# A change to a kernel

A Trainium2 kernel in Tile. Each change is traced through the code before it is run; then its result is given, and at the end why.

## The reference

~~~python
import jax, jax.numpy as jnp
from jax import lax
import numpy as np
D_MODEL = 1024
BATCH = 1
SEQ = 2048
DEPTH = 1
D_MIX = D_MODEL
HEAD_DIM = 64
ATTN_WIDTH = D_MIX // 2
ATTN_HEADS = ATTN_WIDTH // HEAD_DIM
CONV_DIM = D_MIX - ATTN_WIDTH
CONV_GROUPS = 8
CONV_K = 3
D_FF = 2816
BLOCK_Q = 128
EPS = 1e-6
N_MOD = 6
IN_SPLITS = (ATTN_WIDTH, 2 * ATTN_WIDTH, 3 * ATTN_WIDTH, 3 * ATTN_WIDTH + ATTN_HEADS,
             3 * ATTN_WIDTH + ATTN_HEADS + CONV_DIM, 3 * ATTN_WIDTH + ATTN_HEADS + 2 * CONV_DIM)
D_IN = 3 * ATTN_WIDTH + ATTN_HEADS + 3 * CONV_DIM
kernel_name = "hymba_fox_shortconv_convffn_adaln"
def rmsnorm(x, g):
    xf = x.astype(jnp.float32)
    xf = xf * lax.rsqrt(jnp.mean(xf * xf, axis=-1, keepdims=True) + EPS)
    return (xf * g.astype(jnp.float32)).astype(x.dtype)
def causal_dwconv(u, w):
    s = u.shape[1]
    up = jnp.pad(u, ((0, 0), (CONV_K - 1, 0), (0, 0)))
    y = w[0] * up[:, 0:s]
    for k in range(1, CONV_K):
        y = y + w[k] * up[:, k:k + s]
    return y
def forgetting_attention(q, k, v, logf):
    b, s, h, dh = q.shape
    fcum = jnp.cumsum(logf, axis=1)
    fcum = jnp.transpose(fcum, (0, 2, 1))
    scale = 1.0 / np.sqrt(dh)
    outs = []
    for i in range(s // BLOCK_Q):
        q0, q1 = i * BLOCK_Q, (i + 1) * BLOCK_Q
        qb = q[:, q0:q1]
        kb = k[:, :q1]
        vb = v[:, :q1]
        logits = jnp.einsum('bqhd,bkhd->bhqk', qb, kb).astype(jnp.float32) * scale
        logits = logits + fcum[:, :, q0:q1, None] - fcum[:, :, None, :q1]
        q_pos = q0 + jnp.arange(BLOCK_Q)
        k_pos = jnp.arange(q1)
        causal = k_pos[None, :] <= q_pos[:, None]
        logits = jnp.where(causal[None, None], logits, -jnp.inf)
        p = jax.nn.softmax(logits, axis=-1).astype(v.dtype)
        outs.append(jnp.einsum('bhqk,bkhd->bqhd', p, vb))
    return jnp.concatenate(outs, axis=1)
def hybrid_layer(x, c_act, w_ada, b_ada, norm1_g, w_in, b_forget, q_norm_g, k_norm_g,
                 conv_mix_w, w_out, norm2_g, w_up, ffn_conv_w, w_down):
    b, s, _ = x.shape
    mod = (c_act @ w_ada + b_ada)[:, None, :]
    sh1, sc1, g1, sh2, sc2, g2 = jnp.split(mod, N_MOD, axis=-1)
    h = rmsnorm(x, norm1_g) * (1 + sc1) + sh1
    proj = h @ w_in
    q, k, v, fg, xin, bg, cg = jnp.split(proj, IN_SPLITS, axis=-1)
    q = rmsnorm(q.reshape(b, s, ATTN_HEADS, HEAD_DIM), q_norm_g)
    k = rmsnorm(k.reshape(b, s, ATTN_HEADS, HEAD_DIM), k_norm_g)
    v = v.reshape(b, s, ATTN_HEADS, HEAD_DIM)
    logf = jax.nn.log_sigmoid((fg + b_forget).astype(jnp.float32))
    attn = forgetting_attention(q, k, v, logf).reshape(b, s, ATTN_WIDTH)
    conv = bg * causal_dwconv(cg * xin, conv_mix_w)
    mixed = jnp.concatenate([attn, conv], axis=-1)
    x = x + g1 * (mixed @ w_out)
    h2 = rmsnorm(x, norm2_g) * (1 + sc2) + sh2
    u = causal_dwconv(h2 @ w_up, ffn_conv_w)
    u_gate, u_val = jnp.split(u, 2, axis=-1)
    y = (jax.nn.silu(u_gate) * u_val) @ w_down
    return x + g2 * y
def setup_inputs(seed: int = 0) -> dict:
    key = jax.random.key(seed)
    ks = jax.random.split(key, 16)
    f32 = jnp.float32
    nrm = lambda k, shape, std: jax.random.normal(k, shape, f32) * std
    return {
        "x": nrm(ks[0], (BATCH, SEQ, D_MODEL), 1.0),
        "c": nrm(ks[1], (BATCH, D_MODEL), 1.0),
        "w_ada": nrm(ks[2], (DEPTH, D_MODEL, N_MOD * D_MODEL), 0.5 * D_MODEL ** -0.5),
        "b_ada": nrm(ks[3], (DEPTH, N_MOD * D_MODEL), 0.02),
        "norm1_g": 1.0 + nrm(ks[4], (DEPTH, D_MODEL), 0.02),
        "w_in": nrm(ks[5], (DEPTH, D_MODEL, D_IN), D_MODEL ** -0.5),
        "b_forget": jax.random.uniform(ks[6], (DEPTH, ATTN_HEADS), f32, 1.0, 4.0),
        "q_norm_g": 1.0 + nrm(ks[7], (DEPTH, HEAD_DIM), 0.02),
        "k_norm_g": 1.0 + nrm(ks[8], (DEPTH, HEAD_DIM), 0.02),
        "conv_mix_w": nrm(ks[9], (DEPTH, CONV_K, CONV_DIM), CONV_K ** -0.5),
        "w_out": nrm(ks[10], (DEPTH, D_MIX, D_MODEL), D_MIX ** -0.5),
        "norm2_g": 1.0 + nrm(ks[11], (DEPTH, D_MODEL), 0.02),
        "w_up": nrm(ks[12], (DEPTH, D_MODEL, 2 * D_FF), D_MODEL ** -0.5),
        "ffn_conv_w": nrm(ks[13], (DEPTH, CONV_K, 2 * D_FF), CONV_K ** -0.5),
        "w_down": nrm(ks[14], (DEPTH, D_FF, D_MODEL), D_FF ** -0.5),
    }
def reference(x, c, w_ada, b_ada, norm1_g, w_in, b_forget, q_norm_g, k_norm_g,
              conv_mix_w, w_out, norm2_g, w_up, ffn_conv_w, w_down):
    c_act = jax.nn.silu(c)
    for l in range(DEPTH):
        x = hybrid_layer(x, c_act, w_ada[l], b_ada[l], norm1_g[l], w_in[l], b_forget[l],
                         q_norm_g[l], k_norm_g[l], conv_mix_w[l], w_out[l], norm2_g[l],
                         w_up[l], ffn_conv_w[l], w_down[l])
    return x
_drawn_inputs = setup_inputs
def setup_inputs(seed=0):
    import zlib
    import numpy as np
    out = dict(_drawn_inputs(seed))
    spreads = {}
    factors = {'norm1_g': 6.038,
     'q_norm_g': 200.0,
     'k_norm_g': 200.0,
     'norm2_g': 63.172,
     'b_forget': 57.136}
    for name, (base, spread) in spreads.items():
        noise = np.random.default_rng([zlib.crc32(name.encode()), seed]).standard_normal(out[name].shape)
        drawn = base * np.exp(spread * noise) if base else spread * noise
        out[name] = __import__('jax').numpy.asarray(drawn.astype(out[name].dtype))
    for name, factor in factors.items():
        out[name] = (out[name] * factor).astype(out[name].dtype)
    return out
~~~

## The kernel

This version passes the check below. Parts that the changes do not touch are left out, as marked.

~~~python
from contextlib import ExitStack
from itertools import chain
import concourse.bass as bass
import concourse.tile as tile
from concourse import mybir
from concourse.masks import make_identity
from concourse._compat import with_exitstack
F32 = mybir.dt.float32
F32R = mybir.dt.float32r
F16 = mybir.dt.float16
BF16 = mybir.dt.bfloat16
I32 = mybir.dt.int32
# ... lines 13 to 17 left out
P = 128
S = 2048
D = 1024
H = 8
# ... lines 22 to 25 left out
NT = S // P
# ... lines 27 to 60 left out
):
# ... lines 62 to 76 left out
    nf_sc = dram.tile([H, S], F32, name="nf_sc")
# ... lines 78 to 106 left out
    bf_b = const.tile([P, H], F32, name="bf_b")
    fg = const.tile([P, H, NT], F32, name="fg")
# ... lines 109 to 115 left out
        yield V.tensor_scalar(b, v.bitcast(I32), 1, None, op0=ALU.logical_shift_right)
# ... lines 117 to 128 left out
    def mm3(acc, ah, al, bh, bl, first, last, pin=True):
        for a, b, st, sp in ((ah, bh, first, False), (ah, bl, False, False), (al, bh, False, last)):
            ins = T.matmul(acc, lhsT=a, rhs=b, start=st, stop=sp)
            if pin:
                K(ins)
    st = ExitStack()
    end = ctx.enter_context(ExitStack())
    with ExitStack() as ph:
        wpool = ph.enter_context(tc.tile_pool(name="wpool", bufs=8))
        ps_t = ph.enter_context(tc.tile_pool(name="ps_t", bufs=2, space=PSUM))
        ps_m = ph.enter_context(tc.tile_pool(name="ps_m", bufs=6, space=PSUM))
# ... lines 140 to 173 left out
        def weight_group(srcs, shape, tag, at_once=1):
# ... lines 175 to 179 left out
            def steps():
# ... lines 181 to 190 left out
                next(chain)
                yield
                yield
                next(chain, None)
# ... lines 195 to 209 left out
        def conv_group(j):
            return weight_group(
                [
                    w_in[hf * 512 : (hf + 1) * 512, col + j * P : col + (j + 1) * P].rearrange("(k p) n -> p k n", p=P)
                    for col in (3 * AW + H, 3 * AW + H + 2 * CD, 3 * AW + H + CD) for hf in range(2)
# ... lines 215 to 217 left out
        with ExitStack() as pa:
# ... lines 219 to 233 left out
            hf0 = [ha.tile([P, 512], F32, name=f"hf{k}") for k in range(KD)]
# ... lines 235 to 254 left out
            def modulation(j, other=()):
# ... lines 256 to 263 left out
                raw = wpool.tile([P, LINES], F32, tag="wr", name="wvr")[:, 0 : AW + H]
                rv.append(raw)
                nc.sync.dma_start(raw, w_in[j * P : (j + 1) * P, 2 * AW : 3 * AW + H])
                acc = [wap_pool.tile([P, 2 * P], F32, tag=f"mo{e}", name="acc", bufs=2) for e in range(2)]
                for k in range(KD):
                    a = acc[k % 2]
# ... lines 270 to 279 left out
                for s in range(2):
                    for e in range(2):
                        K(T.matmul(
                            pmod[:, s : s + 1], lhsT=acc[e][:, s * P : (s + 1) * P], rhs=ones[:, 0:1], start=e == 0, stop=e == 1
# ... lines 284 to 289 left out
                hi, lo = [wpool.tile([P, LINES], F32R, tag=t, name=t)[:, 0 : AW + H] for t in ("wh", "wl")]
                A.activation(hi, raw, AF.Copy)
                V.tensor_tensor(lo, raw, hi.bitcast(F32), op=ALU.subtract)
                weigh(raw, AW + H, wsum[:, j : j + 1])
# ... lines 294 to 308 left out
            def transpose_in(ch, k):
# ... lines 310 to 312 left out
                hf32 = ap.tile([P, 512], F32, tag="hf", name="hf32", bufs=2) if ch else hf0[k]
# ... lines 314 to 320 left out
            def value_products(pv, ch, t, k):
                ah, al = [h[:, t * P : (t + 1) * P] for h in ((h_hi[k][ch], h_lo[k][ch]) if ch else h0[k])]
                for n in range(2):
                    bh, bl = [w[:, n * 260 : (n + 1) * 260] for w in (wv16 if ch else wv)[k]]
                    mm3(pv[n][:, 0:260], ah, al, bh, bl, k == 0, k == KD - 1)
# ... lines 326 to 328 left out
            def first_scales():
# ... lines 330 to 338 left out
                next(chain)
                yield
                next(chain, None)
# ... lines 342 to 345 left out
                for k in range(KD):
                    t = ap.tile([P, 2 * LINES], F16, tag="wv", name="wv16", bufs=8)
                    pair = t[:, 0 : AW + H], t[:, LINES : LINES + AW + H]
# ... lines 349 to 359 left out
            for k in range(KD + 2):
                if k < KD:
                    modulation(k, () if k else normalize(0))
                if 0 < k <= KD:
                    if k == KD:
                        next(first)
# ... lines 366 to 368 left out
                if k == KD - 1:
                    load_x(1)
                    load_x(2)
                    next(first)
                if k == KD:
                    norms = normalize(1)
                    next(norms)
                if k >= 2:
                    for t in range(3):
                        value_products(early[t], 0, t, k - 2)
                        if k == KD and t == 1:
                            next(first)
            wap.__exit__(None, None, None)
            alloc_h(ph.enter_context(tc.tile_pool(name="hb", bufs=1)), (0, 1))
            next(first)
# ... lines 384 to 393 left out
            for ch in range(4):
# ... lines 395 to 398 left out
                for t in range(4):
# ... lines 400 to 404 left out
                    else:
                        pv = [ps_m.tile([P, 512], F32, tag="mm", name="pv") for _ in range(2)]
                        for k in range(KD):
                            value_products(pv, ch, t, k)
                            if (i, k) == (3, 0):
                                next(first)
# ... lines 411 to 432 left out
                    if i >= 4:
                        next(group)
                    if i >= 12:
                        next(group)
# ... lines 437 to 445 left out
        bp = ph.enter_context(tc.tile_pool(name="bp", bufs=2))
# ... lines 447 to 468 left out
        blk = bp.tile([P, H, NT], F32, tag="s_", name="blk", bufs=1)
        G.affine_select(
            out=blk, in_=ones.rearrange("p (h t) -> p h t", h=H), pattern=[[-NT, H], [0, NT]],
            compare_op=ALU.is_ge, fill=0.0, base=0, channel_multiplier=1,
        )
        G.affine_select(
            out=blk, in_=blk, pattern=[[NT, H], [1, NT]], compare_op=ALU.is_gt, fill=0.0, base=0, channel_multiplier=-1,
        )
        G.affine_select(
            out=blk, in_=blk, pattern=[[NT, H], [0, NT]], compare_op=ALU.is_ge, fill=0.0, base=NT - 1,
# ... lines 479 to 528 left out
        def value_tile(i):
            vt = bp.tile([P, AW], F32, tag="tf", name="vt")
            nc.sync.dma_start(vt, v_sc[i * P : (i + 1) * P, :])
            def split():
                vo = bp.tile([P, H, P], F16, tag="th", name="vo")
# ... lines 534 to 547 left out
        def project(w, units, col, gain, dst_hi, dst_lo, hooks, lull, group):
# ... lines 549 to 563 left out
            for i in range(NT):
                ch, t = divmod(i, 4)
                acc = ps_m.tile([P, 512], F32, tag="mm", name="acc")
                for k in range(KD):
                    ah, al = h_hi[k][ch][:, t * P : (t + 1) * P], h_lo[k][ch][:, t * P : (t + 1) * P]
                    mm3(acc, ah, al, w[k][0], w[k][1], k == 0, k == KD - 1)
# ... lines 570 to 573 left out
                next(group)
                a3 = acc.rearrange("p (h d) -> p h d", d=DH)
                sq = bp.tile([P, 512], F32, tag="z", name="sq")
                A.activation(sq, acc, AF.Square)
                r = bp.tile([P, 16], F32, tag="r", name="r")[:, 0:H]
                V.tensor_reduce(r, sq.rearrange("p (h d) -> p h d", d=DH), axis=AX.X, op=ALU.add)
                V.tensor_scalar(r, r, 1.0 / DH, units[1], op0=ALU.mult, op1=ALU.add)
                rsqrt(bp, r, H, "rq")
                qn = bp.tile([P, H, DH], F32, tag="qn", name="qn", bufs=4)
                V.tensor_tensor(qn, a3, r.unsqueeze(2).broadcast_to([P, H, DH]), op=ALU.mult)
# ... lines 584 to 601 left out
        def modulate(col, q, wms):
            acc = bp.tile([P, 256], F32, tag="mo", name="mo", bufs=2)
            for k, wm in enumerate(wms):
                if k == 0:
                    V.tensor_scalar(acc, wm, cact[:, 0:1], None, op0=ALU.mult)
                else:
                    V.scalar_tensor_tensor(acc, wm, cact[:, k : k + 1], acc, op0=ALU.mult, op1=ALU.add)
            def columns():
                pm = ps_t.tile([P, 512], F32, tag="tr", name="pm")
                for u in range(2):
                    K(T.matmul(
                        pm[:, u : u + 1], lhsT=acc[:, u * P : (u + 1) * P], rhs=ones[:, 0:1], start=True, stop=True
# ... lines 614 to 622 left out
            def rows():
                o = (0 if col == 2 * D else D) + q * 256
                pm = ps_t.tile([P, 512], F32, tag="tr", name="pm")
                K(T.matmul(pm[:, 0:256], lhsT=ones, rhs=acc, start=True, stop=True))
# ... lines 627 to 747 left out
        for j in range(4):
# ... lines 749 to 753 left out
            for ch in range(4):
# ... lines 755 to 764 left out
                for name in ("x", "c", "b"):
                    pr[name] = ps_m.tile([P, 512], F32, tag="mm", name="pr")
                    for k in range(KD):
                        wh, wl = w[name][k // 4]
                        mm3(pr[name], wh[:, k % 4, :], wl[:, k % 4, :], h_hi[k][ch], h_lo[k][ch], k == 0, k == KD - 1)
# ... lines 770 to 773 left out
                    if j < 3:
                        next(convs[j + 1][2])
                    next(wsums)
# ... lines 777 to 788 left out
                elif j == 3:
                    next(scales)
# ... lines 791 to 800 left out
    fb = end.enter_context(tc.tile_pool(name="fb", bufs=1))
# ... lines 802 to 812 left out
    order = (4, 5, 6, 7, 0, 1, 2, 3)
    wo, kept, src, wps, mp = {}, {}, {}, {}, {}
    def load_out(n):
        hf, k = n // 8, order[n % 8]
        n0 = hf * 512
        wo[k, hf] = t = fb.tile([P, 512], F32, tag=f"wo{k}{hf}", name="wo")
        K(nc.sync.dma_start(t, w_out[k * P : (k + 1) * P, n0 : n0 + 512]))
        if n == 0:
            wo["junk"] = fb.tile([P, 1024], BF16, tag="src7", name="junk")
        return (
            lambda: K(G.tensor_tensor(t, t, gates[:, n0 : n0 + 512], op=ALU.mult)),
            lambda: K(A.activation(wo["junk"][:, 0:512], t, AF.Abs, accum_out=sums[:, n : n + 1])),
        )
    def out_scales(pool):
        K(V.tensor_reduce(om[:, 0:1], vmax, axis=AX.X, op=ALU.max))
        K(V.scalar_tensor_tensor(om[:, 0:1], vi, 32768.0, om[:, 0:1], op0=ALU.mult, op1=ALU.max))
        K(V.tensor_reduce(om[:, 1:2], sums, axis=AX.X, op=ALU.max))
        yield
        gm = rim[0:2, 22:24]
        pt = pool.tile([P, 512], F32, tag="x", name="pt")
        K(T.transpose(pt[0:2, 0:P], om, ident))
        top = rim[0:2, 24:25]
        K(V.tensor_reduce(top, pt[0:2, 0:P], axis=AX.X, op=ALU.max))
        K(V.tensor_tensor(gm, ident[0:2, 0:2], top.broadcast_to([2, 2]), op=ALU.mult))
        yield
        pt = pool.tile([P, 512], F32, tag="x", name="pt")
        K(T.matmul(pt[:, 0:2], lhsT=ones[0:2, :], rhs=gm, start=True, stop=True))
        s0, s1 = pt[:, 0:2], pt[:, 2:4]
        b0, b1 = s0.bitcast(I32), s1.bitcast(I32)
        K(V.tensor_scalar(s1, s0, 2.0**-40, 2.0**60, op0=ALU.max, op1=ALU.min))
        K(V.tensor_scalar(b0, b1, 0x7F800000, None, op0=ALU.bitwise_and))
        K(V.reciprocal(s1, s0))
        K(V.tensor_scalar(b0, b1, 0x7F800000, None, op0=ALU.bitwise_and))
        K(V.tensor_scalar(osc, s0, 16384.0, None, op0=ALU.mult))
        yield
        K(V.tensor_tensor(oinv, osc[:, 0:1], osc[:, 1:2], op=ALU.mult))
        K(V.reciprocal(oinv, oinv))
        yield
    def load_mixed(Q, i):
        k, cols = order[i], slice(Q * 512, (Q + 1) * 512)
        src[Q, k] = fb.tile([P, 512], F32, tag=f"src{i}", name="src")
        K(nc.sync.dma_start(src[Q, k], m_at[k][:, cols] if k < 4 else m_cv[k - 4][:, cols]))
    def scaled_pair(tile, raw, scale):
        hi, lo = tile[:, 0:512], tile[:, 512:1024]
        K(A.activation(hi, raw, AF.Copy, scale=scale))
        K(V.scalar_tensor_tensor(lo, raw, scale, hi, op0=ALU.mult, op1=ALU.subtract))
        return hi, lo
    def prepare(Q, hf, i):
        k = order[i]
        if Q == 0:
            if (hf, i // 2) not in wps:
                wps[hf, i // 2] = fq.tile([P, 2048], F16, tag=("hi", "lo")[hf], name="wp", bufs=4)
            n0 = i % 2 * 1024
            wps["k", k, hf] = scaled_pair(wps[hf, i // 2][:, n0 : n0 + 1024], wo[k, hf], osc[:, 1:2])
        if hf == 0:
            mp[Q, k] = scaled_pair(fb.tile([P, 1024], F16, tag=f"wo{k}{Q % 2}", name="mp"), src[Q, k], osc[:, 0:1])
            if Q < 3:
                load_mixed(Q + 1, i)
    def mixed(pool):
        todo = [(Q, hf, i) for Q in range(4) for hf in range(2) for i in range(8)]
        early = pool.tile([P, 4096], F16, tag="at", name="early")
        k = order[0]
        wps["k", k, 0] = scaled_pair(early[:, 0:1024], wo[k, 0], osc[:, 1:2])
        mp[0, k] = scaled_pair(early[:, 1024:2048], src[0, k], osc[:, 0:1])
        later = [*todo[1:6], todo[0], *todo[6:]]
        ready = 0
        yield
        for n, (Q, hf, i) in enumerate(todo):
            n0, k = hf * 512, order[i]
            rows = [slice((Q * 4 + t) * P, (Q * 4 + t + 1) * P) for t in range(4)]
            while ready < min(n + (2 if n < 6 else 3 if n < 14 else 5), 64):
                prepare(*later[ready])
                ready += 1
            if hf == 0 and i == 2:
                if Q < 3:
                    kept[Q] = [wide_temp()[:, 0:D] if Q == 1 else raw_tile() for _ in range(4)]
                    for xp, r in zip(kept[Q], rows):
                        K(nc.sync.dma_start(xp, x[r, :]))
            if Q == 3 and i == 2:
                kept[3] = [fb.tile([P, 512], F32, tag=f"src{4 * hf + t}", name="x_q") for t in range(4)]
                for xp, r in zip(kept[3], rows):
# ... lines 894 to 904 stand in the diff
                    K(V.scalar_tensor_tensor(xp, acc[t], oinv, xp, op0=ALU.mult, op1=ALU.add))
                    if Q == 3:
                        G.dma_start(x1_sc[Q * 4 + t][:, n0 : n0 + 512], xp)
                    elif hf:
                        G.dma_start(x1_sc[Q * 4 + t], kept[Q][t])
            yield
    with ExitStack() as ph:
        cs = ph.enter_context(tc.tile_pool(name="cs", bufs=6))
        cp = ph.enter_context(tc.tile_pool(name="cp", bufs=2))
        ps_s = st.enter_context(tc.tile_pool(name="ps_s", bufs=4, space=PSUM, side="right"))
        ps_x = ph.enter_context(tc.tile_pool(name="ps_x", bufs=3, space=PSUM))
        ps_o = ph.enter_context(tc.tile_pool(name="ps_o", bufs=1, space=PSUM))
        def load_values(pr):
            v16 = cp.tile([P, NT, 2, P], F16, tag="v16", name="v16")
            src = v16_sc[pr].rearrange("(t p) a d -> p t a d", p=P)
            return v16, [lambda t=t: nc.sync.dma_start(v16[:, t : t + 4], src[:, t : t + 4]) for t in range(0, NT, 4)]
        v16 = []
        tile, steps = load_values(0)
        for step in steps:
            step()
        v16.append(tile)
        ring = ps_o.tile([P, 512], F32, name="po").rearrange("p (a b d) -> p a b d", b=2, d=DH)
        rings = [ring[:, a] for a in range(4)]
        chunks = []
        heads = {0: head}
        for h in range(H):
            for u in range(NT // 2):
                rows = [], []
                for p, i in enumerate((NT - 1 - u, u)):
                    w = (i + 1) * P
                    for c0 in range(0, w, 512):
                        rows[p].append((h, u, p, i, c0, min(w - c0, 512), c0 + 512 >= w))
                for n in range(4):
                    chunks += [r[n] for r in rows if n < len(r)]
        products = []
        def product(g):
            if len(products) > g:
                return
            while len(products) < min(g + GROUP, len(chunks)):
                h, u, _, i, c0, cw, last = chunks[len(products)]
                kk, qh, ql, nf = heads[h]
                qt = slice(i * P, (i + 1) * P)
                ps = ps_s.tile([P, 512], F32, tag="s", name="ps")
                K(T.matmul(ps[:, 0:cw], lhsT=qh[:, qt], rhs=kk[:, c0 : c0 + cw], start=True, stop=False))
                K(T.matmul(ps[:, 0:cw], lhsT=ql[:, qt], rhs=kk[:, c0 : c0 + cw], start=False, stop=not last))
                if last:
                    K(T.matmul(ps[:, cw - P : cw], lhsT=ident_b, rhs=maskb, start=False, stop=True))
                products.append(ps)
        taken[0] = 0
        tops = [cs.tile([P, 2, 4], F32, name=f"top{u}", bufs=1) for u in range(NT // 2)]
        for top in tops:
            G.memset(top, -3.0e38)
        def scores(un):
            nf = heads[un["h"]][3]
            un["s"] = s_t = cs.tile([P, WU], F32, tag="s", name="s_t", bufs=3)
            mx = tops[un["u"]]
            if un["u"] % 2 == 0:
                un["ll"] = cs.tile([P, 4], F32, tag="l", name="l", bufs=6)
            else:
                un["ll"] = units[-2]["ll"]
            un["l"] = un["ll"][:, 2 * (un["u"] % 2) : 2 * (un["u"] % 2) + 2]
            un["parts"] = [(NT - 1 - un["u"], NT - un["u"], 0), (un["u"], un["u"] + 1, NT - un["u"])]
            while taken[0] < len(chunks) and chunks[taken[0]][:2] == (un["h"], un["u"]):
                _, _, p, i, c0, cw, last = chunks[taken[0]]
                o0 = p * (NT - un["u"]) * P
                product(taken[0] + LEAD)
                ps = products[taken[0]]
                products[taken[0]] = None
                taken[0] += 1
                g = c0 // 512
                K(V.tensor_tensor_reduce(
                    out=s_t[:, o0 + c0 : o0 + c0 + cw], in0=ps[:, 0:cw], in1=nf[:, c0 : c0 + cw], scale=1.0,
                    scalar=-3.0e38,
                    op0=ALU.add, op1=ALU.max, accum_out=mx[:, p, g : g + 1],
                ))
                yield
            un["mx"] = cs.tile([P, 2], F32, tag="mx", name="mx")
            K(V.tensor_reduce(un["mx"], mx, axis=AX.X, op=ALU.max))
        def weights(un):
            s_t = un["s"]
# ... lines 985 to 1021 left out
                yield
        def values(un):
            near, far = un["t"]
            h = un["h"]
            rings.append(rings.pop(0))
            po2 = rings[0]
            for p, (i, n, b0) in enumerate(un["parts"]):
                po = po2[:, p, :]
                for b in range(n):
                    g = b0 + b
                    t = near[:, :, g, :] if g < WB else far[:, :, g - WB, :]
                    v = v16[h // 2][:, b, h % 2, :]
                    vh, vl = v[:, 0:DH], v[:, DH:P]
                    K(T.matmul(po, lhsT=t[:, 0, :], rhs=vh, start=b == 0, stop=False))
                    K(T.matmul(po, lhsT=t[:, 0, :], rhs=vl, start=False, stop=False))
                    K(T.matmul(po, lhsT=t[:, 1, :], rhs=vh, start=False, stop=b == n - 1))
                    if b % 4 == 3:
                        yield
            u = un["u"]
            if u < 6:
                if u != 3:
                    yield
                divide(un)
        def divide(un):
            h, u, po2 = un["h"], un["u"], rings[0]
            o = un["at"][:, NT - 1 - u : u - 1 if u else None : 2 * u + 1 - NT, (h % 2) * DH : (h % 2 + 1) * DH]
            K(V.tensor_tensor(o, po2, un["l"].unsqueeze(2).broadcast_to([P, 2, DH]), op=ALU.mult))
        def divide_early(un):
            for _ in range(4):
                yield
            if un["u"] >= 6:
                divide(un)
        def store(at, pr, chs):
            for ch in chs:
                pt = ps_x.tile([P, 512], F32, tag="x", name="pt")
                for t in range(4):
                    K(T.transpose(pt[:, t * P : (t + 1) * P], at[:, ch * 4 + t, :], ident))
                if pr < 3:
                    tm = fb.tile([P, 512], F32, tag=f"src{ch}", name="tm")
                else:
                    tm = cp.tile([P, 1024], F32, tag="wide", name="tm", bufs=3)[:, 0:512]
                K(A.activation(tm, pt, AF.Copy, scale=vi))
                nc.sync.dma_start(m_at[pr][:, ch * 512 : (ch + 1) * 512], tm)
                yield
        units = []
        gate_slots = [8 * h + u for h in range(1, 7) for u in (0, 2, 7)][:16]
        slow = []
        gated = []
        nu = NT // 2
        for s in range(H * nu + 8):
            h, u = divmod(s, nu)
            run = []
            if h < H:
                if u == 0:
                    steps = [[] for _ in range(7)]
                    if h + 1 < H:
                        heads[h + 1], steps = load_head(h + 1)
                    if h % 2 and h + 1 < H:
                        tile, v_steps = load_values(h // 2 + 1)
                        v16.append(tile)
                        for n, step in enumerate(v_steps):
                            steps[3 + n].append(step)
                    if h % 2 == 0:
                        at = cp.tile([P, NT, P], F32, tag="at", name="at")
                else:
                    for step in steps[u - 1]:
                        step()
                units.append({"h": h, "u": u, "at": at})
            for back, stage in ((1, weights), (0, scores), (4, divide_early), (3, lows), (2, turn), (4, values)):
                if 0 <= s - back < H * nu:
                    run.append(stage(units[s - back]))
            if s >= 16 and s % 16 in (0, 4):
                slow.append(store(units[s - 5]["at"], (s - 16) // 16, (0, 3) if s % 16 == 0 else (1, 2)))
            if s in gate_slots:
                gated.append(load_out(gate_slots.index(s)))
            if (H - 1) * nu <= s < H * nu - 1:
                load_mixed(0, s - (H - 1) * nu)
            if s == 54:
                slow.append(out_scales(ps_x))
            if s == H * nu - 1:
                mix = mixed(cp)
            if s == H * nu:
                st.close()
                fq = end.enter_context(tc.tile_pool(name="fq", bufs=2, side="right"))
                ps_d = end.enter_context(tc.tile_pool(name="ps_d", bufs=4, space=PSUM, side="right"))
            n = 0
            while run or n < 3:
                run = [g for g in run if next(g, 1) is None]
# ... lines 1110 to 1123 stand in the diff
    with ExitStack() as ph:
        fp = ph.enter_context(tc.tile_pool(name="fp", bufs=1))
        ps_u = ph.enter_context(tc.tile_pool(name="ps_u", bufs=3, space=PSUM))
        ps_n = ph.enter_context(tc.tile_pool(name="ps_n", bufs=1, space=PSUM))
        def temp():
            return fp.tile([P, 512], F32, tag="t2", name="t2", bufs=NTEMP)
        def wide_temp():
            return fp.tile([P, 1040], F32, tag="w4", name="w4", bufs=5)[:, 0:1026]
        bt = {}
        def high(raw, hi):
            K(A.activation(hi, raw, AF.Copy))
        def low(raw, hi, lo):
            K(V.tensor_tensor(lo, raw, hi, op=ALU.subtract))
        def pair(name, k):
            both = fp.tile([P, 1024], F16, tag=f"{name}{k}", name=name)
            bt[name, k] = both[:, 0:512], both[:, 512:1024]
            return bt[name, k]
        diff = lambda o, a, b: K(V.tensor_tensor(o, a, b, op=ALU.subtract))
        xn = {}
        def columns(Q, k):
            pt = ps_n.tile([P, 512], F32, tag="n", name="pt")
            for t in range(4):
                K(T.transpose(pt[:, t * P : (t + 1) * P], xn[Q][t][:, k * P : (k + 1) * P], ident))
            h = temp()
            K(A.activation(h, pt, AF.Identity, bias=sh2[:, k : k + 1], scale=a2[:, k : k + 1]))
            return h
        part = {}
        def sum_of(i, y):
            junk = fp.tile([P, D], BF16, tag="t2", name="junk", bufs=NTEMP)
            K(A.activation(junk, y, AF.Abs, accum_out=part["rim"][:, i : i + 1]))
        def operand_scales():
            rim = part["rim"]
            m, gm, top, sc, inv = rim[:, 24:26], rim[0:2, 28:30], rim[0:2, 32:33], rim[:, 36:38], rim[:, 40:41]
            sum_of(NPAIR - 1, part["y"])
            yield
            yield
            K(V.tensor_reduce(m[:, 0:1], rim[:, 0:NPAIR], axis=AX.X, op=ALU.max))
            K(V.tensor_copy(m[:, 1:2], bf_b[:, 0:1]))
            yield
            yield
            pt = ps_n.tile([P, 512], F32, tag="n", name="pt")
            K(T.transpose(pt[0:2, 0:P], m, ident))
            yield
            K(V.tensor_reduce(top, pt[0:2, 0:P], axis=AX.X, op=ALU.max))
            K(V.tensor_scalar(gm, ident[0:2, 0:2], top, None, op0=ALU.mult))
            yield
            yield
            pt = ps_n.tile([P, 512], F32, tag="n", name="pt")
            K(T.matmul(pt[:, 0:2], lhsT=ones[0:2, :], rhs=gm, start=True, stop=True))
            yield
            bits = sc.bitcast(I32)
            K(V.tensor_scalar(sc, pt[:, 0:2], 2.0**-40, 2.0**60, op0=ALU.max, op1=ALU.min))
            K(V.tensor_scalar(bits, bits, 0x7F800000, None, op0=ALU.bitwise_and))
            K(V.reciprocal(sc, sc))
            yield
            K(V.tensor_scalar(bits, bits, 0x7F800000, None, op0=ALU.bitwise_and))
            K(V.tensor_scalar(sc, sc, 4096.0, None, op0=ALU.mult))
            K(V.tensor_tensor(inv, sc[:, 0:1], sc[:, 1:2], op=ALU.mult))
            K(V.reciprocal(inv, inv))
            yield
        def norm2(Q):
            if Q == 0:
                part["rim"] = fp.tile([P, 96], F32, name="rim2")
            ss = fp.tile([P, 16], F32, tag="ss", name="ss", bufs=2)[:, 0:4]
            xn[Q] = kept[Q]
            for t in range(4):
                junk = fp.tile([P, D], BF16, tag="t2", name="junk", bufs=NTEMP)
                K(A.activation(junk, xn[Q][t], AF.Square, accum_out=ss[:, t : t + 1]))
                if t % 2:
                    yield
            K(V.tensor_scalar(ss, ss, 1.0 / D, EPS, op0=ALU.mult, op1=ALU.add))
            for ins in rsqrt_steps(fp, ss, 4, "r"):
                K(ins)
            for t in range(4):
                K(V.tensor_scalar(xn[Q][t], xn[Q][t], ss[:, t : t + 1], None, op0=ALU.mult))
                if t % 2:
                    yield
            for k in range(4):
                if Q % 2 == 0:
                    for n, name in enumerate(("b11", "b21")):
# ... lines 1204 to 1208 left out
                    continue
# ... lines 1210 to 1246 left out
        def norm2_late(Q):
# ... lines 1248 to 1309 left out
            def go_on():
                for g in list(running):
                    if next(g, 1):
# ... lines 1313 to 1333 left out
        def up_pair():
            n, j = divmod(used[0], 4)
            used[0] += 1
            return [fb.tile([P, 1024], F16, tag=f"wo{order[2 * j + e]}{n % 2}", name="pair") for e in range(2)]
# ... lines 1338 to 1388 left out
        def kept_first():
            wts = kept_weights(0)
            ready["ops"] = next(wts)
            ready["wts"] = wts
            yield
        def first_weights():
            wts = up_weights(0)
            ready["ops"] = next(wts)
            ready["wts"] = wts
            for _ in range(5):
                next(wts)
# ... lines 1400 to 1466 left out
        def up(hv):
            def product(acc, pair, name, first):
                ah, al = pair
                for k in range(4):
# ... lines 1471 to 1474 left out
                    ):
                        K(T.matmul(acc, lhsT=a, rhs=b, start=st, stop=sp, skip_group_check=True))
# ... lines 1477 to 1502 left out
            for i in range(NPAIR):
                o11, o12, os2, os4, os3, o22, os1 = ops
                flush()
                X, Y, Z = [
                    (ps_u.tile([P, 512], F32, tag="u", name="acc") if i % 2 else ps_d.tile([P, 512], F32, tag="d", name="acc"))
                    for _ in range(3)
                ]
                next(wts)
                if last:
                    next(last)
                next(wts)
# ... lines 1514 to 1518 left out
                ops = next(wts)
                p1 = temp()
                K(A.activation(p1, X, AF.Copy))
                if last:
                    next(last)
# ... lines 1524 to 1529 left out
                next(wts)
                if last:
                    next(last)
                product(X, o12, "b21", False)
                K(A.activation(gate[:, 2:514], X, AF.Copy))
                next(wts)
                next(wts)
# ... lines 1537 to 1546 left out
                next(wts)
# ... lines 1548 to 1550 left out
                next(wts)
# ... lines 1552 to 1556 left out
        def down(hv, side):
# ... lines 1558 to 1567 left out
            def banks(kinds):
                return [
                    ps_d.tile([P, 512], F32, tag="d", name="acc") if k == "d" else ps_u.tile([P, 512], F32, tag="u", name="acc")
# ... lines 1571 to 1590 left out
            def evict(p, t):
                a = acc[t]
# ... lines 1593 to 1618 left out
            for e, (p, j) in enumerate(todo):
# ... lines 1620 to 1632 left out
                if e >= 5:
                    next(operands, None)
# ... lines 1635 to 1640 left out
                if j == 0 and p in (0, 2, 3, 5):
                    acc = banks({0: "dddd", 2: "uuud", 3: "dddu", 5: "uudd"}[p])
                if j != NJ - 2:
                    for t in range(4):
                        c = slice(t * P, (t + 1) * P)
                        for jj in (j,) if j < NJ - 1 else (j - 1, j):
# ... lines 1647 to 1649 left out
                            ):
                                K(T.matmul(acc[t], lhsT=a[:, c], rhs=b, start=st, stop=sp, skip_group_check=True))
# ... lines 1652 to 1655 left out
                next(side, None)
# ... lines 1657 to 1661 left out
        for n, _ in enumerate(mix, 8):
            if n >= 17 and n % 8 != 7:
                next(early, None)
# ... lines 1665 to 1690 left out
~~~

## The check

Each version is built for the chip and then run in the instruction-level simulator with its race detector on. The run must end, and the outputs must be finite and agree with the reference within bounds. A version can fail by a data race, a semaphore race, a deadlock, NaN or inf, wrong values, a read of memory that it has not written, or a refusal by the build. The simulator fills memory that was never written with NaN and refuses most reads of bytes that still belong to an earlier tile. Tile gives a tile its slot at its first write; tiles of one tag take their slots in the order in which the code first writes them, while other ready work may be reordered; a deadlock over slots is found when the kernel is built. The race detector takes semaphore waits and drains, with what follows from them, as order. Queue order serves between TensorE's matmuls and transposes, except in the row-tile case below; on another engine it does not order a compute instruction's write after an earlier compute instruction's read, whatever the distance. It also counts as data races, when nothing orders them, two engines on one PSUM bank and 32-partition quadrant, reads included; two matmuls from different row tiles of one tiling mode into one bank and quadrant; and two Pool instructions in which different Q7 cores both read or both write the same 16 partitions, the cores being counted from each operand's start partition. A wait on an engine's compute instruction covers its earlier compute instructions. Most reads of SBUF or PSUM bytes last written under another tensor's name are refused, padding included.

## Change 1, to the kernel above

~~~diff
--- before.py
+++ after.py
@@ -894,11 +894,14 @@
                     K(nc.sync.dma_start(xp, x[r, n0 : n0 + 512]))
             if i == 0:
                 acc = [ps_d.tile([P, 512], F32, tag="d", name="acc") for _ in range(4)]
-            if i != 6:
-                for t in range(4):
-                    for e in (i,) if i < 7 else (6, 7):
-                        a, b = [m[:, t * P : (t + 1) * P] for m in mp[Q, order[e]]]
-                        mm3(acc[t], a, b, *wps["k", order[e], hf], e == 0, e == 7)
+            if i == 6:
+                continue
+            for t in range(4):
+                if i == 7 and t == 2:
+                    yield
+                for e in (i,) if i < 7 else (6, 7):
+                    a, b = [m[:, t * P : (t + 1) * P] for m in mp[Q, order[e]]]
+                    mm3(acc[t], a, b, *wps["k", order[e], hf], e == 0, e == 7)
             if i == 7:
                 for t in range(4):
                     xp = kept[Q][t][:, n0 : n0 + 512] if Q < 3 else kept[Q][t]
@@ -1110,14 +1113,14 @@
                 n += 1
                 if n == 3:
                     slow = [g for g in slow if next(g, 1) is None]
+                    if s == H * nu:
+                        load_mixed(0, 7)
+                    if s >= H * nu - 1:
+                        next(mix)
             if s - 2 in gate_slots:
                 gated[gate_slots.index(s - 2)][0]()
             if s - 4 in gate_slots:
                 gated[gate_slots.index(s - 4)][1]()
-            if s == H * nu:
-                load_mixed(0, 7)
-            if s >= H * nu - 1:
-                next(mix)
         for g in slow:
             for _ in g:
                 pass
~~~

### Trace

**Step 1. The diff, hunk by hunk.**
- Hunk 1, in `mixed`: `if i != 6:` becomes `if i == 6: continue`, which also skips the closing `yield`. At i = 7 a new `yield` stands between the matmuls of t = 1 and t = 2. It touches `acc` (ps_d tag "d", 4 banks), the prepares of fq "wp", fb `wo{k}{Q%2}` and `src{i}`, and the interleaving with the callers.
- Hunk 2, in the attention loop: `load_mixed(0, 7)` and `next(mix)` move from the end of the round into the `n == 3` block, after the `slow` step. It touches fb `src7`, a read of `m_at[3]`, the cp "at" slot of `early`, and the order of K-pinned instructions.

**Step 2. Does the number of yields still match the callers?** Before, each group of eight items gave 8 yields. Now i = 0..5 give 6, i = 6 gives none, and i = 7 gives the middle one and the closing one, so 8 again. With the opening `yield` the total stays 65. `next(mix)` runs for s = 63..71, nine times: the opening one, then eight for (Q 0, hf 0). At s = 70 items 6 and 7 are entered and t = 0, 1 issued. At s = 71 come t = 2, 3 and the evictions. `enumerate(mix, 8)` then begins at item 8, as before, so its tests on n keep their alignment.

**Step 3. Is the moved block executed exactly once per round?** `while run or n < 3` raises n by one per trip and always reaches 3, even at s = 68..71 when the stage list is empty (the largest `back` is 4, so a stage needs s ≤ 67). n passes 3 once, so neither a missed nor a doubled `next(mix)` occurs. `mix` is created at the top of s = 63, before that round's while loop. `fq` and `ps_d` are opened at the top of s = 64, before the first item needs them.

**Step 4. The arithmetic of item 7.** For each t the loop still takes e = 6 then 7, with `e == 0` for start and `e == 7` for stop. Chain t has its start at i = 0 and its stop at i = 7. Each `acc[t]` has its own 2 KiB bank, so work run during the middle yield, in other banks, cannot clear its written bits. The evictions still follow all four t. Every product appears once.

**Step 5. Are the operands ready when items 6 and 7 run in one resumption?** The prepare bound at n = 4 is 6, which covers (0,0,5) and the repeated (0,0,0). At n = 5 it is 7 and adds (0,0,6). At n = 6 it is 9 and adds (0,0,7) and (0,1,0). At n = 7 it is 10. `prepare` precedes `continue`, so skipping the rest of item 6 skips no preparation. Pairs 6 and 7 exist before the matmuls of item 7.

**Step 6. `load_mixed(0, 7)` now earlier: is `m_at[3]` columns 0:512 written first?** `order[7]` is 3, so this reads chunk 0 of pr 3. At s = 64 `slow.append(store(units[59]["at"], 3, (0, 3)))` comes before the while loop. In the n == 3 block `slow = [...]` advances it through chunk 0, including `nc.sync.dma_start(m_at[pr]...)`, and only then does `load_mixed(0, 7)` follow. The program order is write then read, on a tracked DRAM tile, so a completion wait is generated. Queue order alone would not serve here: the Trainium skill's DMA page says that only a completion semaphore orders two dependent DMAs. Chunk 0 holds tiles 0..3, from u = 0..3, whose `values` end at s = 63.

**Step 7. Later reads of `m_at[3]`.** `prepare(0,0,7)` calls `load_mixed(1, 7)`, which reads columns 512:1024, chunk 1. That happens at n = 6, s = 70. The store of (1, 2) is appended at s = 68, writes chunk 1 there and chunk 2 at s = 69. Chunk 3 was written at s = 65. All precede s = 70.

**Step 8. `early` at s = 63, n == 3.** It is the fifth "at" tile with bufs=2 and takes the slot of pr 2's. Those tiles are last read by `store(..., 2, (1, 2))`, at s = 52 and 53. It is 4096 × 2 = 8192 bytes, equal to 16 × 128 × 4. `src[0, 4]` was loaded at s = 56, and `osc` is finished by `out_scales`, whose resumptions are s = 54..57. Both come earlier in the code.

**Step 9. PSUM at s = 64.** ps_s closes at the top of the round. Its last readers are the `tensor_tensor_reduce` of s = 63, traced already, and the printed `values`, `divide` and `store` use ring and ps_x. The four ps_d banks wait on those readers. The mix matmuls now sit between `values` matmuls in the TensorE order. The ring bank keeps its own groups, and no other engine gains access to a ps_d bank before its eviction.

**Step 10. Can pinned order and slots close a cycle?** The moved instructions depend on earlier code: `src7` on `junk`, last used at s = 52, and the load on the store just traced. `mp[0, k]` takes `wo{k}0` after `scaled_pair` has read `wo[k, 0]`. None waits for a later trip of the same round. The printed tags of the remaining stages do not include fq or `wo*`. Lines 985 to 1021 are left out, so their tags cannot be checked.

**Step 11. The middle yield in the later loop.** At n % 8 == 6, `next(early, None)` now follows t = 0, 1 of item 7 and its prepare. Moved ahead of that call are `later[35]` = (2,0,3) at n = 31, `later[51]` = (3,0,3) at n = 47 and `later[19]` = (1,0,3) at n = 15, where no `early` runs yet. The slot of `mp[2, k]` was last read by item 11, and that of `mp[3, k]` by item 27, both long traced. At n = 55 and 63 the prepares do nothing or are used up. `kept[Q]` is completed by the evictions after the call at n % 8 == 6, which was also so before, so `norm2` reads no tile earlier relative to its writer. The assembly of `early` is left out.

**Step 12. Weighing.** No operand, shape or space changes, and yield counts and data order hold. The riskiest access is the load of `m_at[3]` inside the round. It is closed by the `slow = [...]` line standing before `load_mixed(0, 7)`. What remains is a slot cycle through unprinted stages, which no printed line supports. The forecast is that the version passes.

Verdict before the run: it passes the check (chance of passing: 90 in 100).

### Result

The version passed the check. It also gave the right result on a Trainium2 chip.

## Why change 1 passed

A near version produced NaN or inf:

~~~text
NonfiniteError: m_at3_74 has 65536 nan elements, 100%
~~~

From that version to this one:

~~~diff
--- before.py
+++ after.py
@@ -1106,5 +1106,4 @@
             if s == H * nu:
                 st.close()
-                load_mixed(0, 7)
                 fq = end.enter_context(tc.tile_pool(name="fq", bufs=2, side="right"))
                 ps_d = end.enter_context(tc.tile_pool(name="ps_d", bufs=4, space=PSUM, side="right"))
@@ -1115,4 +1114,6 @@
                 if n == 3:
                     slow = [g for g in slow if next(g, 1) is None]
+                    if s == H * nu:
+                        load_mixed(0, 7)
                     if s >= H * nu - 1:
                         next(mix)
~~~

The easiest place to break was the early load of `m_at[3]`. `order[7]` is 3, so `load_mixed(0, 7)` reads columns 0:512. These are written only by the `(0, 3)` store appended at s = 64, whose first resumption is `slow = [g for g in slow if next(g, 1) is None]`. This version calls the load directly after that line, still in program order after the write. Tile then supplies the wait for the dependent DMA. By the Trainium skill's page "DMA: Bandwidth & Descriptors", queue order alone would not.

The near version had `load_mixed(0, 7)` beside `st.close()`, at the top of the same round, before any resumption of that store. The code had written nothing to those columns, so there was no write to wait for. The message fits: 65536 elements of `m_at3_74` are 128 × 512, exactly the loaded slice, all NaN as never-written memory is. `load_mixed(0, 7)` is the only call that the two versions place differently; `next(mix)` stands in the same place in both.

The matmul split holds because eight yields per group remain, `prepare` runs before `continue`, and each `acc[t]` keeps its bank. The order rule comes from the code, the NaN fill from the check's rules.

The trace in hindsight. The forecast was right. Step 6 decided it: it found that the store's first resumption must precede the load and quoted the line that ensures this. The near version's message confirms that hazard. One count in step 8 is slightly off: `out_scales` has four yields, so it is resumed five times, at s = 54..58; the last resumption only ends it. `osc` is written at s = 56, so the step's conclusion stands. Recounted: nine `next(mix)` calls at s = 63..71, 65 yields in all, chunk 1 stored at s = 68 and read at s = 70, and the fifth "at" tile taking the slot of pr 2's. Step 10 rested partly on left-out stages and step 11 on the left-out assembly of `early`. The pass settles the slot-cycle doubt of step 10 for this build, and the correct chip run leaves no fault showing from the middle yield.

To carry over. When a load moves earlier within a round driven by generators, find the resumption that issues the write of exactly the slice read and check that the load is traced after it. Tile orders a read only behind a write already issued in the code.
